# A change to a kernel

A Trainium2 kernel in raw Bass for eight cores. Each change is traced through the code before it is run; then its result is given, and at the end why.

## The inputs

From the reference program:

~~~python
D_MODEL = 1024
BATCH = 4
SEQ = 8192
DEPTH = 1
CHUNK = 64
MIX_WIDTH = D_MODEL
CONV_WIDTH = D_MODEL // 2
CONV_HEADS = 8
CONV_K = 31
GMLP_WIDTH = D_MODEL // 2
GMLP_HEADS = 8
GMLP_HEAD_DIM = GMLP_WIDTH // GMLP_HEADS
GMLP_CHUNK = 2 * CHUNK
IN_WIDTH = 2 * CONV_WIDTH + 2 * GMLP_WIDTH
D_FF = 2816
FFN_CONV_K = 3
NORM_EPS = 1e-6
LN_EPS = 1e-5
kernel_name = "hybrid_conformer_gmlp_convffn_block"
def setup_inputs(seed: int = 0) -> dict:
    key = jax.random.key(seed)
    ks = jax.random.split(key, 24)
    f32 = jnp.float32
    nrm = lambda k, s, scale: jax.random.normal(k, s, f32) * scale
    L = DEPTH
    return {
        "x": jax.random.normal(ks[0], (BATCH, SEQ, D_MODEL), f32),
        "mix_norm_g": 1.0 + nrm(ks[1], (L, D_MODEL), 0.02),
        "w_in": nrm(ks[2], (L, D_MODEL, IN_WIDTH), D_MODEL ** -0.5),
        "b_in": nrm(ks[3], (L, IN_WIDTH), 0.02),
        "conv_a_w": nrm(ks[4], (L, CONV_K, CONV_WIDTH), CONV_K ** -0.5),
        "conv_a_b": nrm(ks[5], (L, CONV_WIDTH), 0.02),
        "ln_a_g": 1.0 + nrm(ks[6], (L, CONV_WIDTH), 0.02),
        "ln_a_b": nrm(ks[7], (L, CONV_WIDTH), 0.02),
        "ln_b_g": 1.0 + nrm(ks[8], (L, GMLP_WIDTH), 0.02),
        "ln_b_b": nrm(ks[9], (L, GMLP_WIDTH), 0.02),
        "w_spatial": nrm(ks[10], (L, GMLP_HEADS, GMLP_CHUNK, GMLP_CHUNK), GMLP_CHUNK ** -0.5),
        "b_spatial": 1.0 + nrm(ks[11], (L, GMLP_HEADS, GMLP_CHUNK), 0.02),
        "w_out": nrm(ks[12], (L, MIX_WIDTH, D_MODEL), MIX_WIDTH ** -0.5),
        "ffn_norm_g": 1.0 + nrm(ks[13], (L, D_MODEL), 0.02),
        "w_up": nrm(ks[14], (L, D_MODEL, 2 * D_FF), D_MODEL ** -0.5),
        "conv_f_w": nrm(ks[15], (L, FFN_CONV_K, 2 * D_FF), FFN_CONV_K ** -0.5),
        "conv_f_b": nrm(ks[16], (L, 2 * D_FF), 0.02),
        "w_down": nrm(ks[17], (L, D_FF, D_MODEL), D_FF ** -0.5),
        "final_norm_g": 1.0 + nrm(ks[18], (D_MODEL,), 0.02),
    }
~~~

## The kernel

This version passes the check below. Parts that the changes do not touch are left out, as marked.

~~~python
import numpy as np
from contextlib import ExitStack
import concourse.bass as bass
import concourse.mybir as mybir
from concourse.bass_utils import run_bass_kernel_spmd
F32 = mybir.dt.float32
BF16 = mybir.dt.bfloat16
AF = mybir.ActivationFunctionType
ALU = mybir.AluOpType
NCORES = 8
D = 1024
SEQ = 8192
TOK = 4096
HALO = 128
TT = 512
NT = TOK // TT
DFF = 2816
NFC = DFF // 128
KD = D // 128
RMS_EPS = 1e-6
LN_EPS = 1e-5
NSLOT = 4
# ... lines 23 to 26 left out
C_BIN = 24
C_CB = 36
C_LAG = 40
C_LAB = 44
C_CFW = 48
# ... lines 32 to 42 stand in the diff
def tile_len(ti):
# ... lines 44 to 81 stand in the diff
        return stage[2]
    if stage[0] == "invv":
        return 3
    if stage[0] == "up":
        return 6 + stage[2]
# ... lines 87 to 89 left out
def bank_plan(order):
# ... lines 91 to 94 left out
    def take(label, hold=False):
        for _ in range(8):
            b = state["next"]
            state["next"] = (b + 1) % 8
            if b not in held:
                if hold:
                    held.add(b)
                count[b] += 1
                plan[label] = (b, count[b])
                return
        raise RuntimeError("all banks are held")
    for stage in order:
        kind = stage[0]
        if kind == "bsp":
# ... lines 109 to 115 stand in the diff
                take(stage + (e,))
        elif kind == "invv":
            for s in range(tile_len(stage[1]) // 128):
                take(stage + (s,))
        elif kind == "sp":
            for ch in range(4):
                take(stage + (ch,))
        elif kind == "conv":
            take(stage)
        elif kind == "st2":
# ... lines 126 to 139 left out
        elif kind == "dn":
            _, ti, sw, gi = stage
# ... lines 142 to 158 left out
def build_nc():
    nc = bass.Bass("TRN2", target_bir_lowering=False)
    dt = nc.dram_tensor
    xT = dt("xT", [D, HALO + TOK], F32, kind="ExternalInput").ap()
    w_in = dt("w_in", [D, 2048], F32, kind="ExternalInput").ap()
    w_out = dt("w_out", [D, D], F32, kind="ExternalInput").ap()
    w_up = dt("w_up", [D, 2 * DFF], F32, kind="ExternalInput").ap()
    w_down = dt("w_down", [DFF, D], F32, kind="ExternalInput").ap()
    vecs_d = dt("vecs", [128, NV], F32, kind="ExternalInput").ap()
    tiles_d = dt("tiles", [128, 2, 512], F32, kind="ExternalInput").ap()
# ... lines 169 to 174 stand in the diff
    xT_v = xT.rearrange("(k p) t -> p k t", p=128)
    outT_v = outT.rearrange("(k p) t -> p k t", p=128)
    w_in_v = w_in.rearrange("(k p) e -> p k e", p=128)
    w_out_v = w_out.rearrange("(k p) e -> p k e", p=128)
    w_up_v = w_up.rearrange("(k p) e -> p k e", p=128)
    w_dn_v = w_down.rearrange("(c p) e -> p c e", p=128)
    order = stage_order()
    plan = bank_plan(order)
    norm_no = {s[1:]: m for m, s in enumerate(x for x in order if x[0] == "sq")}
    uses = [s for s in order if unit_of(s) is not None]
    use_no = {s: n for n, s in enumerate(uses)}
# ... lines 186 to 190 left out
    for n, s in enumerate(uses):
        u, slot = unit_of(s), n % NSLOT
        if first_use[u] == n:
            cast_total[slot] += 64 if 6 <= u < 17 else 16
            keep_total[slot] += 16
            filled.append(cast_total[slot])
        else:
            load_total[slot] += 16
            filled.append(load_total[slot])
        kept.append(keep_total[slot])
# ... lines 201 to 207 stand in the diff
        o_done = [sem(f"o_done{k}") for k in range(KD)]
        full = [sem(f"ps_full{b}") for b in range(8)]
        free = [sem(f"ps_free{b}") for b in range(8)]
        p_zero = sem("p_zero")
        d_const = sem("d_const")
        d_wsm = sem("d_wsm")
        d_lbb = sem("d_lbb")
        d_diag = sem("d_diag")
        s_shift = sem("s_shift")
        a_sq = sem("a_sq")
        a_rstd = sem("a_rstd")
        d_y = sem("d_y")
        d_yh = sem("d_yh")
        a_gv = sem("a_gv")
        d_bn = sem("d_bn")
        a_rsb = sem("a_rsb")
        d_vln = sem("d_vln")
        d_sgu = sem("d_sgu")
        d_cev = sem("d_cev")
        d_var = sem("d_var")
        a_ra = sem("a_ra")
        d_lna = sem("d_lna")
        a_silu = sem("a_silu")
        a_up = sem("a_up")
        d_hist = sem("d_hist")
        d_v0 = sem("d_v0")
        p_add = sem("p_add")
# ... lines 235 to 244 stand in the diff
        a = sb("a", [128, 4, 31 + TT], BF16)
        ash = sb("ash", [128, 16, TT + 28], BF16)
        cu = sb("cu", [128, 4, TT], F32)
        vt = sb("vt", [128, 4, 512], F32)
        vln = sb("vln", [128, 4, 512], BF16)
        lbb = [vln[:, i, :] for i in range(2)]
        lbv = vt[:, 2, :]
# ... lines 252 to 260 stand in the diff
        bbuf = [sb(f"bb{i}", [128, TT], F32) for i in range(2)]
        ed = [sb(f"ed{i}", [128, NFC, 2, 2], F32) for i in range(2)]
# ... lines 263 to 272 stand in the diff
        bst = sb("bst", [128, 4, 6], F32)
        bag = sb("bag", [128, 4, 2], F32)
        rsb = sb("rsb", [128, 4], F32)
        psb = [es.enter_context(nc.psum_tensor(f"ps{i}", [128, 512], F32)) for i in range(8)]
        block = es.enter_context(nc.Block())
        vcol = lambda c: vecs[:, c:c + 1]
        bank = lambda label: psb[plan[label][0]]
        full_of = lambda label: (full[plan[label][0]], plan[label][1])
        free_of = lambda label: (free[plan[label][0]], plan[label][1])
        fsem = lambda label: full[plan[label][0]]
        rsem = lambda label: free[plan[label][0]]
        slot_w = lambda n: ring[n % NSLOT][:].rearrange("p (k e) -> p k e", k=KD)
# ... lines 285 to 292 stand in the diff
            if u < 4:
                return [(rv, w_in_v[:, :, IN_COLS[u]:IN_COLS[u] + 512])]
            if u < 6:
                return [(rv, w_out_v[:, :, (u - 4) * 512:(u - 3) * 512])]
            if u < 17:
                pairs = []
                for pr in range(2):
                    c0 = (2 * (u - 6) + pr) * 128
                    pairs.append((rv[:, :, 2 * pr * 128:(2 * pr + 1) * 128], w_up_v[:, :, c0:c0 + 128]))
                    pairs.append((rv[:, :, (2 * pr + 1) * 128:(2 * pr + 2) * 128], w_up_v[:, :, DFF + c0:DFF + c0 + 128]))
                return pairs
            sw, gi = divmod(u - 17, 3)
            f0, n = DN_GROUPS[gi]
# ... lines 306 to 313 left out
        dn_read = sem("dn_read")
        @block.tensor
        def _(pe):
# ... lines 317 to 323 left out
            for stage in order:
# ... lines 325 to 328 left out
                if kind == "bsp":
                    pe.wait_ge(d_lbb, 2)
                    pe.wait_ge(d_wsm, 8)
# ... lines 332 to 339 left out
                elif kind == "stat":
                    _, which, ti = stage
# ... lines 342 to 345 left out
                    pe.wait_ge(a_sq, m * KD + KD)
                    group(stage, [(onesm[:], mx[:, k, 0:T]) for k in range(KD)], bank(stage)[:, 0:T])
                elif kind == "in":
                    _, ti, u = stage
                    T = tile_len(ti)
                    w = slot_w(n)
                    if u == 0:
                        pe.wait_ge(d_y, norm_no["g1", ti] * KD + KD)
# ... lines 354 to 361 left out
                elif kind == "sp":
# ... lines 363 to 365 left out
                    for ch in range(4):
# ... lines 367 to 369 left out
                        for s in range(nsub):
                            for hh in range(2):
                                c0 = ch * 128 + hh * 64
# ... lines 373 to 375 left out
                elif kind == "conv":
                    _, ti, ch = stage
                    T = tile_len(ti)
                    if ti == 0:
                        pe.wait_ge(d_diag, 1)
# ... lines 381 to 389 left out
                elif kind == "st2":
                    ti = stage[1]
                    T = tile_len(ti)
                    for ch in range(4):
                        pe.wait_ge(*free_of(("conv", ti, ch)))
                    group(("mean", ti), [(ones5[:], y1[:, ch, 0:T]) for ch in range(4)], bank(("mean", ti))[:, 0:T])
                    group(("msq", ti), [(ones5[:], y1[:, 4 + ch, 0:T]) for ch in range(4)], bank(("msq", ti))[:, 0:T])
                elif kind == "out":
                    _, ti, u = stage
# ... lines 399 to 405 left out
                elif kind == "up":
                    _, ti, j = stage
                    w = slot_w(n)
                    if j == 0:
                        pe.wait_ge(d_y, norm_no["g2", ti] * KD + KD)
                        if ti == 1:
                            pe.wait_ge(d_yh, 1)
                    for pr in range(2):
# ... lines 414 to 418 left out
                        if ti == 1:
                            b, use = plan[("yh", jj)]
                            if use > 1:
                                pe.wait_ge(free[b], use - 1)
                            for v, wf in ((0, wg), (1, wv)):
                                for k in range(KD):
                                    mm = pe.matmul(psb[b][:, 2 * v:2 * v + 2], wf(k), yh[:, k, :], start=k == 0, stop=k == KD - 1)
                            mm.then_inc(full[b], 1)
                elif kind == "dn":
                    _, ti, sw, gi = stage
                    f0, cnt = DN_GROUPS[gi]
# ... lines 430 to 437 stand in the diff
                            pe.wait_ge(free[b], use - 1)
                        for c in range(cnt):
                            mm = pe.matmul(psb[b][:, :], rv[:, c, i * 128:(i + 1) * 128], g[:, f0 + c, :],
                                           start=f0 + c == 0, stop=f0 + c == NFC - 1)
                        if gi == 2 and i < 3:
                            mm.then_inc(full[b], 1)
                    if gi < 2:
# ... lines 445 to 448 left out
        def _(act):
            def gate_tail(ti, jj):
                ag = acc[set_of(ti, jj)][0]
                act.wait_ge(p_add, up_no(ti, jj) + 1)
                act.activation(out=ag[:, 2:TT], in_=ag[:, 2:TT], func=AF.Silu).then_inc(a_gate, 1)
            for stage in order:
                kind = stage[0]
                if kind == "sq":
                    _, which, ti = stage
                    T = tile_len(ti)
                    m = norm_no[which, ti]
                    if m > 0:
# ... lines 461 to 468 stand in the diff
                        if which == "g2":
# ... lines 470 to 483 stand in the diff
                    act.activation(out=st_r[:, 0:T], in_=bank(label)[:, 0:T], func=AF.Ln, bias=vcol(C_EPSR),
                                   scale=1.0).then_inc(rsem(label), 1)
                    act.wait_ge(*free_of(label))
                    act.activation(out=st_r[:, 0:T], in_=st_r[:, 0:T], func=AF.Exp, scale=-0.5).then_inc(a_rstd, 1)
                elif kind == "in" and stage[2] in (0, 2):
                    _, ti, u = stage
                    T = tile_len(ti)
                    for e in range(4):
# ... lines 492 to 499 stand in the diff
                            act.wait_ge(*free_of(("in", ti, 1, e)))
                            act.activation(out=cu[:, e, 0:T], in_=bank(label)[:, 0:T], func=AF.Gelu,
                                           bias=vcol(C_BIN + 8 + e), scale=1.0).then_inc(rsem(label), 1)
                elif kind == "invv":
                    ti = stage[1]
                    for s in range(tile_len(ti) // 128):
                        act.wait_ge(*free_of(stage + (s,)))
                        act.activation(out=vt[:, s, :], in_=vt[:, s, :], func=AF.Gelu).then_inc(a_gv, 1)
                elif kind == "vln":
# ... lines 509 to 517 left out
                elif kind == "conv":
                    _, ti, ch = stage
                    T = tile_len(ti)
                    act.wait_ge(*full_of(stage))
                    act.wait_ge(d_sgu, ti * 4 + ch + 1)
                    src = bank(stage)[:, 0:T]
# ... lines 524 to 527 left out
                elif kind == "lna":
                    ti = stage[1]
                    T = tile_len(ti)
                    act.wait_ge(*free_of(("msq", ti)))
                    if ti > 0:
                        act.wait_ge(d_lna, 8 * ti)
                    act.activation(out=st_ra[:, 0:T], in_=st_t[:, 0:T], func=AF.Ln, bias=vcol(C_EPSL), scale=1.0).then_inc(a_ra, 1)
                    act.wait_ge(a_ra, 2 * ti + 1)
                    act.activation(out=st_ra[:, 0:T], in_=st_ra[:, 0:T], func=AF.Exp, scale=-0.5).then_inc(a_ra, 1)
                    for ch in range(4):
                        act.wait_ge(d_lna, 8 * ti + 2 * ch + 2)
                        act.activation(out=mx[:, ch, 0:T], in_=cu[:, ch, 0:T], func=AF.Silu, bias=vcol(C_LAB + ch),
                                       scale=vcol(C_LAG + ch)).then_inc(a_silu, 1)
                elif kind == "up":
                    _, ti, j = stage
                    for jj in (2 * j, 2 * j + 1):
                        no = up_no(ti, jj)
                        ag, av = acc[set_of(ti, jj)]
                        gate, val = ("gate", ti, jj), ("val", ti, jj)
                        if ti == 1:
                            act.wait_ge(*full_of(("yh", jj)))
                            act.activation(out=hist[:, jj, :, 0:2], in_=bank(("yh", jj))[:, 0:4].rearrange("p (a b) -> p a b", a=2),
                                           func=AF.Identity, bias=0.0, scale=vcol(C_HM)).then_inc(rsem(("yh", jj)), 1)
                        act.wait_ge(*full_of(gate))
                        if no >= 2:
                            act.wait_ge(p_add, no - 1)
                        if no >= NSET:
                            act.wait_ge(p_g, no - NSET + 1)
                        act.activation(out=ag[:, 2:TT], in_=bank(gate)[:, 2:TT], func=AF.Identity,
                                       bias=vcol(C_CFB + jj), scale=vcol(C_CFW + 88 + jj))
                        act.activation(out=bbuf[jj % 2][:, 2:TT], in_=bank(gate)[:, 1:TT - 1], func=AF.Identity, bias=0.0,
                                       scale=vcol(C_CFW + 44 + jj)).then_inc(a_up, 1)
                        act.wait_ge(*full_of(val))
                        act.activation(out=av[:, 2:TT], in_=bank(val)[:, 2:TT], func=AF.Identity,
                                       bias=vcol(C_CFB + NFC + jj), scale=vcol(C_CFW + 88 + NFC + jj)).then_inc(a_up, 1)
                        if jj > 0:
                            gate_tail(ti, jj - 1)
# ... lines 565 to 580 stand in the diff
                    dve.tensor_copy(out=lbb[0], in_=lbv).then_inc(d_lbb, 1)
                    dve.wait_ge(d_lbb, 1)
                    dve.tensor_tensor(out=lbb[1], in0=lbv, in1=lbb[0], op=ALU.subtract).then_inc(d_lbb, 1)
                    dve.wait_ge(*full_of(stage))
# ... lines 585 to 610 stand in the diff
                elif kind == "in" and stage[2] == 1:
                    ti = stage[1]
                    T = tile_len(ti)
                    if ti == 0:
                        dve.wait_ge(p_zero, 1)
                    if ti > 0:
                        dve.wait_ge(d_cev, ti)
                    for e in range(4):
                        label = stage + (e,)
                        dve.wait_ge(*free_of(("in", ti, 0, e)))
                        dve.wait_ge(*full_of(label))
                        dve.scalar_tensor_tensor(out=a[:, e, 30:30 + T], in0=bank(label)[:, 0:T], scalar=vcol(C_BIN + e),
                                                 in1=cu[:, e, 0:T], op0=ALU.add, op1=ALU.mult).then_inc(rsem(label), 1)
                elif kind == "invv":
                    ti = stage[1]
                    for s in range(tile_len(ti) // 128):
# ... lines 627 to 634 stand in the diff
                        dve.wait_ge(d_bn, 2 * no + 1)
                        dve.bn_aggr(out=bag[:, s, :], in_=bst[:, s, :]).then_inc(d_bn, 1)
                elif kind == "vln":
                    ti = stage[1]
                    dve.wait_ge(a_rsb, 2 * ti + 2)
                    for s in range(tile_len(ti) // 128):
                        dve.tensor_scalar(out=vln[:, s, :], in0=vt[:, s, :], scalar1=bag[:, s, 0:1], scalar2=rsb[:, s:s + 1],
                                          op0=ALU.subtract, op1=ALU.mult).then_inc(d_vln, 1)
                elif kind == "sp":
# ... lines 644 to 646 left out
                    for ch in range(4):
                        label = stage + (ch,)
                        dve.wait_ge(*full_of(label))
                        if ch == 0:
                            dve.wait_ge(*free_of(("bsp",)))
                        else:
                            dve.wait_ge(d_sgu, ti * 4 + ch)
                        dve.scalar_tensor_tensor(out=st_t[:, 0:T].rearrange("p (s t) -> p s t", t=128),
# ... lines 655 to 657 left out
                                                 op0=ALU.mult, op1=ALU.add).then_inc(rsem(label), 1)
                        dve.wait_ge(*free_of(label))
                        dve.wait_ge(*free_of(("in", ti, 2, ch)))
                        dve.tensor_tensor(out=mx[:, 4 + ch, 0:T], in0=st_t[:, 0:T], in1=cu[:, ch, 0:T], op=ALU.mult).then_inc(d_sgu, 1)
                elif kind == "cev":
# ... lines 663 to 665 left out
                    dve.tensor_scalar(out=a[:, :, 0:30], in0=a[:, :, T:T + 30], scalar1=vcol(C_HM if ti == 0 else C_ONE),
                                      scalar2=None, op0=ALU.mult).then_inc(d_cev, 1)
                elif kind == "lna":
# ... lines 669 to 671 left out
                    dve.wait_ge(*full_of(mean))
                    dve.tensor_copy(out=st_mu[:, 0:T], in_=bank(mean)[:, 0:T]).then_inc(rsem(mean), 1)
                    dve.wait_ge(*free_of(mean))
                    dve.tensor_tensor(out=st_t[:, 0:T], in0=st_mu[:, 0:T], in1=st_mu[:, 0:T], op=ALU.mult).then_inc(d_var, 1)
                    dve.wait_ge(d_var, ti + 1)
                    dve.wait_ge(*full_of(msq))
                    dve.tensor_tensor(out=st_t[:, 0:T], in0=bank(msq)[:, 0:T], in1=st_t[:, 0:T], op=ALU.subtract).then_inc(rsem(msq), 1)
                    for ch in range(4):
                        dve.wait_ge(*free_of(("conv", ti, ch)))
                        dve.tensor_tensor(out=cu[:, ch, 0:T], in0=cu[:, ch, 0:T], in1=st_mu[:, 0:T], op=ALU.subtract).then_inc(d_lna, 1)
                        dve.wait_ge(d_lna, 8 * ti + 2 * ch + 1)
                        dve.wait_ge(a_ra, 2 * ti + 2)
                        dve.tensor_tensor(out=cu[:, ch, 0:T], in0=cu[:, ch, 0:T], in1=st_ra[:, 0:T], op=ALU.mult).then_inc(d_lna, 1)
                elif kind == "out":
                    _, ti, u = stage
# ... lines 687 to 693 stand in the diff
                    _, ti, j = stage
                    for jj in (2 * j, 2 * j + 1):
                        no = up_no(ti, jj)
                        h0 = 4 * (ti - 1)
                        ag, av = acc[set_of(ti, jj)]
                        gate, val = ("gate", ti, jj), ("val", ti, jj)
                        gp, vp = bank(gate), bank(val)
                        ends = lambda p: p[:, 0:TT].rearrange("p (a b) -> p a b", b=2)[:, 0:TT // 2:TT // 2 - 1, :]
                        kept_cols = lambda v: hist[:, jj, v, h0 + 2:h0 + 6].rearrange("p (a b) -> p a b", b=2)
                        dve.wait_ge(a_up, 2 * no + 1)
                        dve.tensor_copy(out=kept_cols(0), in_=ends(gp)).then_inc(d_hist, 1)
                        dve.scalar_tensor_tensor(out=ag[:, 2:TT], in0=gp[:, 0:TT - 2], scalar=vcol(C_CFW + jj), in1=ag[:, 2:TT],
                                                 op0=ALU.mult, op1=ALU.add).then_inc(rsem(gate), 1)
                        dve.wait_ge(a_up, 2 * no + 2)
                        dve.tensor_copy(out=kept_cols(1), in_=ends(vp)).then_inc(d_hist, 1)
                        dve.scalar_tensor_tensor(out=av[:, 2:TT], in0=vp[:, 0:TT - 2], scalar=vcol(C_CFW + NFC + jj), in1=av[:, 2:TT],
                                                 op0=ALU.mult, op1=ALU.add).then_inc(d_v0, 1)
                        dve.wait_ge(d_v0, no + 1)
# ... lines 712 to 744 stand in the diff
        @block.gpsimd
        def _(pool):
            def gate_mul(ti, jj):
                ag, av = acc[set_of(ti, jj)]
                pool.wait_ge(a_gate, up_no(ti, jj) + 1)
                pool.wait_ge(*free_of(("val", ti, jj)))
                if jj == 0 and ti > 1:
                    pool.wait_ge(*full_of(("dn", ti - 1, 7)))
                pool.tensor_tensor(out=g[:, jj, 2:TT], in0=ag[:, 2:TT], in1=av[:, 2:TT], op=ALU.mult).then_inc(p_g, 1)
            pool.memset(a[:], 0.0).then_inc(p_zero, 1)
            loaded = 0
            for stage in order:
                kind = stage[0]
                n = use_no.get(stage)
                while n is not None and loaded < min(n + NSLOT, len(uses)):
                    u = unit_of(uses[loaded])
                    if first_use[u] == loaded:
# ... lines 762 to 764 left out
                        for dst, src in load_pairs(u, loaded % NSLOT):
                            pool.dma_start(out=dst, in_=src).then_inc(w_cast[loaded % NSLOT], 16)
                    loaded += 1
                if kind == "up":
                    _, ti, j = stage
                    for jj in (2 * j, 2 * j + 1):
                        ag = acc[set_of(ti, jj)][0]
                        pool.wait_ge(*free_of(("gate", ti, jj)))
                        pool.tensor_tensor(out=ag[:, 2:TT], in0=ag[:, 2:TT], in1=bbuf[jj % 2][:, 2:TT], op=ALU.add).then_inc(p_add, 1)
                        if jj > 0:
                            gate_mul(ti, jj - 1)
                        if jj == NFC - 1:
                            gate_mul(ti, jj)
# ... lines 778 to 784 stand in the diff
                kind = stage[0]
                n = use_no.get(stage)
                while n is not None and loaded < min(n + NSLOT, len(uses)):
                    u = unit_of(uses[loaded])
                    slot = loaded % NSLOT
                    if first_use[u] == loaded:
                        sp.wait_ge(w_cast[slot], filled[loaded])
                        sp.dma_start(out=scr[u], in_=ring[slot][:]).then_inc(w_kept[slot], 16)
                    else:
                        sp.wait_ge(*unit_read(loaded - NSLOT))
                        if kept[loaded - NSLOT]:
                            sp.wait_ge(w_kept[slot], kept[loaded - NSLOT])
                        sp.wait_ge(w_kept[first_use[u] % NSLOT], kept[first_use[u]])
                        sp.dma_start(out=ring[slot][:], in_=scr[u]).then_inc(w_full[slot], 16)
                    loaded += 1
                if kind == "shift":
                    ti = stage[1]
                    T = tile_len(ti)
                    if ti == 0:
                        sp.wait_ge(p_zero, 1)
                    else:
                        sp.wait_ge(d_cev, ti)
                        sp.wait_ge(*full_of(("conv", ti - 1, 3)))
                    for e in range(4):
                        sp.wait_ge(*free_of(("in", ti, 1, e)))
                    by_chunk = ash[:].rearrange("p (c j) w -> p c j w", j=4)
                    for r in range(4):
                        for j in range(4):
# ... lines 813 to 833 stand in the diff
def _host_inputs(x, mix_norm_g, w_in, b_in, conv_a_w, conv_a_b, ln_a_g, ln_a_b, ln_b_g, ln_b_b,
                 w_spatial, b_spatial, w_out, ffn_norm_g, w_up, conv_f_w, conv_f_b, w_down, final_norm_g):
    f = lambda v: np.asarray(v, dtype=np.float32)
    x = f(x)
    col = lambda v, n: f(v).reshape(n, 128).T
    vecs = np.zeros((128, NV), np.float32)
    vecs[:, C_G1:C_G1 + 8] = col(mix_norm_g[0], 8)
    vecs[:, C_G2:C_G2 + 8] = col(ffn_norm_g[0], 8)
    vecs[:, C_G3:C_G3 + 8] = col(final_norm_g, 8)
    vecs[:, C_BIN:C_BIN + 12] = col(f(b_in[0])[:1536], 12)
    vecs[:, C_CB:C_CB + 4] = col(conv_a_b[0], 4)
    vecs[:, C_LAG:C_LAG + 4] = col(ln_a_g[0], 4)
    vecs[:, C_LAB:C_LAB + 4] = col(ln_a_b[0], 4)
    cfw = f(conv_f_w[0])
    for tap in range(3):
        vecs[:, C_CFW + tap * 44:C_CFW + (tap + 1) * 44] = col(cfw[tap], 44)
    vecs[:, C_CFB:C_CFB + 44] = col(conv_f_b[0], 44)
    vecs[:, C_LBG:C_LBG + 4] = col(ln_b_g[0], 4)
    vecs[:, C_ONE] = 1.0
    vecs[:, C_EPSR] = RMS_EPS
    vecs[:, C_EPSL] = LN_EPS
# ... lines 855 to 861 stand in the diff
    wsT = np.ascontiguousarray(f(w_spatial[0]).transpose(2, 0, 1))
    maskT = np.triu(np.ones((128, 128), np.float32))
    bsr = np.repeat(f(b_spatial[0]), 64, axis=0).reshape(4, 128, 128).transpose(1, 0, 2)
    common = {
# ... lines 866 to 872 stand in the diff
        b, half = divmod(c, 2)
        t0 = half * TOK
        xt = np.zeros((D, HALO + TOK), np.float32)
        xt[:, HALO:] = x[b, t0:t0 + TOK, :].T
        v = vecs.copy()
        if half:
# ... lines 879 to 885 left out
def kernel(**inputs):
# ... lines 887 to 890 left out
    for c in range(NCORES):
        b, half = divmod(c, 2)
        out[b, half * TOK:(half + 1) * TOK, :] = res.results[c]["outT"].T
    return out
~~~

## The check

Each version is built for the chip and then run in the instruction-level simulator with its race detector on. The run must end, and the outputs must be finite and agree with the reference within bounds. A version can fail by a data race, a semaphore race, a deadlock, NaN or inf, wrong values, a read of memory that it has not written, or a refusal by the build. The simulator fills memory that was never written with NaN and refuses most reads of bytes that still belong to an earlier tile.

## Change 1, to the kernel above

~~~diff
--- before.py
+++ after.py
@@ -32,11 +32,12 @@
 C_CFB = 180
 C_HM = 224
 C_ONE = 225
-C_CAW = 226
-C_LBG = C_CAW + 128
+C_LBG = 226
 C_EPSR = C_LBG + 4
 C_EPSL = C_EPSR + 1
 NV = C_EPSL + 1
+NX = 3
+EDGES = ((0, 8), (8, 16), (16, 22))
 IN_COLS = {0: 512, 1: 0, 2: 1024, 3: 1536}
 DN_GROUPS = ((0, 8), (8, 8), (16, 6))
 G_COL = {"g1": C_G1, "g2": C_G2, "g3": C_G3}
@@ -44,38 +45,73 @@
     return HALO if ti == 0 else TT
 def tile_col(ti):
     return 0 if ti == 0 else HALO + (ti - 1) * TT
-def mixer_order(ti):
-    head = [("sq", "g1", ti), ("stat", "g1", ti), ("y", "g1", ti)]
-    mid = [("in", ti, 0), ("in", ti, 1), ("in", ti, 2), ("shift", ti), ("invv", ti), ("vln", ti), ("cev", ti), ("sp", ti),
-           ("conv", ti, 0), ("conv", ti, 1), ("conv", ti, 2), ("conv", ti, 3), ("st2", ti), ("lna", ti), ("out", ti, 4), ("out", ti, 5)]
-    tail = [("sq", "g2", ti), ("stat", "g2", ti), ("y", "g2", ti)]
-    return head + mid + tail
-MIX_SLOTS = (4, 5, 5, 6, 6, 7, 7, 7, 7, 9, 9, 9, 9, 10, 10, 11, 11, 13, 13, 14, 14, 15)
+def norm_order(which, ti):
+    return [("sq", which, ti), ("stat", which, ti), ("y", which, ti, 0), ("y", which, ti, 1)]
+def front_order(ti):
+    return norm_order("g1", ti) + [("in", ti, 0), ("in", ti, 1), ("in", ti, 2), ("shift", ti), ("invv", ti), ("vln", ti), ("cev", ti)]
+def back_order(ti):
+    return [("sp", ti)] + [("conv", ti, ch) for ch in range(4)] + [("st2", ti), ("lna", ti), ("out", ti, 4), ("out", ti, 5)]
+def load_x(ti):
+    return [("lx", ti, part) for part in range(4)]
 def stage_order():
-    order = [("lx", 0, 0, 8), ("lx", 1, 0, 8)]
-    halo = mixer_order(0)
-    order += halo[:4] + [("bsp",), ("diag",)] + halo[4:]
-    order += [("yh",), ("lx", 2, 0, 8)]
-    order += mixer_order(1)
+    order = load_x(0) + load_x(1)
+    halo = front_order(0)
+    order += halo[:5] + [("bsp",), ("diag",)] + halo[5:] + back_order(0) + norm_order("g2", 0) + [("yh",)]
+    order += load_x(2) + load_x(3)
+    order += front_order(1) + back_order(1) + norm_order("g2", 1)
     for ti in range(1, NT + 1):
         between = {}
-        if ti > 1:
-            between.setdefault(0, []).append(("sq", "g3", ti - 1))
-            between.setdefault(1, []).extend([("stat", "g3", ti - 1), ("y", "g3", ti - 1)])
-            if ti + 1 <= NT:
-                between[1] += [("lx", ti + 1, 0, 4), ("lx", ti + 1, 4, 8)]
-            for i, slot in enumerate((3, 4, 5, 6)):
-                between.setdefault(slot, []).append(("store", ti - 1, (i, 4 + i)))
-        if ti + 1 <= NT:
-            for stage, slot in zip(mixer_order(ti + 1), MIX_SLOTS):
-                between.setdefault(slot, []).append(stage)
+        def put(slot, *stages):
+            between.setdefault(slot, []).extend(stages)
+        nxt, far = ti + 1, ti + 2
+        if ti == 1:
+            n1 = norm_order("g1", 2)
+            put(0, *n1, ("in", 2, 0))
+            put(1, ("in", 2, 1))
+            put(2, ("in", 2, 2), ("shift", 2))
+            put(3, ("invv", 2), ("vln", 2), ("cev", 2))
+        else:
+            n3 = norm_order("g3", ti - 1)
+            put(0, n3[0])
+            put(1, n3[1], n3[2])
+            put(2, n3[3])
+            for i in range(4):
+                put(3 + i, ("store", ti - 1, (2 * i, 2 * i + 1)))
+            if far <= NT:
+                for i, stage in enumerate(load_x(far)):
+                    put(7 + i, stage)
+            if nxt <= NT:
+                put(1, ("vln", nxt))
+                put(2, ("cev", nxt))
+        if nxt <= NT:
+            put(5, ("sp", nxt))
+            put(6, ("conv", nxt, 0), ("conv", nxt, 1))
+            put(7, ("conv", nxt, 2), ("conv", nxt, 3))
+            put(8, ("st2", nxt), ("lna", nxt))
+            put(10, ("out", nxt, 4))
+            put(11, ("out", nxt, 5))
+            n2 = norm_order("g2", nxt)
+            if far <= NT:
+                n1 = norm_order("g1", far)
+                put(12, n1[0])
+                put(12, n1[1], n1[2], n1[3], n2[0])
+                put(13, n2[1], ("in", far, 0))
+                put(14, n2[2], n2[3], ("in", far, 1))
+                put(15, ("in", far, 2), ("shift", far))
+                put(16, ("invv", far))
+            else:
+                put(12, n2[0])
+                put(13, n2[1])
+                put(14, n2[2], n2[3])
         units = [("up", ti, j) for j in range(11)] + [("dn", ti, sw, gi) for sw in range(2) for gi in range(3)]
         for slot, stage in enumerate(units):
+            if slot in (5, 9, 11):
+                order.append(("edgemul", ti, {5: 0, 9: 1, 11: 2}[slot]))
             order.append(stage)
-            if stage[0] == "up" and stage[2] == 10:
-                order.append(("edge", ti))
+            if slot in (3, 7, 10):
+                order.append(("edge", ti, {3: 0, 7: 1, 10: 2}[slot]))
             order += between.get(slot, [])
-    order += [("sq", "g3", NT), ("stat", "g3", NT), ("y", "g3", NT), ("store", NT, tuple(range(KD)))]
+    order += norm_order("g3", NT) + [("store", NT, tuple(range(KD)))]
     return order
 def unit_of(stage):
     if stage[0] in ("in", "out"):
@@ -109,7 +145,7 @@
             take(stage)
         elif kind == "stat":
             take(stage, hold=True)
-        elif kind == "y":
+        elif kind == "y" and stage[3] == 0:
             held.discard(plan[("stat", stage[1], stage[2])][0])
         elif kind == "in":
             for e in range(4):
@@ -169,6 +205,7 @@
     wsT_d = dt("wsT", [128, 8, 128], F32, kind="ExternalInput").ap()
     mask_d = dt("maskT", [128, 128], F32, kind="ExternalInput").ap()
     bs_d = dt("bs", [128, 4, 128], F32, kind="ExternalInput").ap()
+    taps_d = dt("taps", [128, 128], F32, kind="ExternalInput").ap()
     ident_d = dt("ident", [128, 32], F32, kind="ExternalInput").ap()
     outT = dt("outT", [D, TOK], F32, kind="ExternalOutput").ap()
     scr = dt("scr", [NUNIT, 128, SLOT_EL], BF16, kind="Internal").ap()
@@ -201,7 +238,7 @@
     with ExitStack() as es:
         sem = lambda name: es.enter_context(nc.semaphore(name))
         cst = sem("cst")
-        x_in = [[sem(f"x_in{i}_{k}") for k in range(2)] for i in range(2)]
+        x_in = [sem(f"x_in{i}") for i in range(NX)]
         w_cast = [sem(f"w_cast{i}") for i in range(NSLOT)]
         w_full = [sem(f"w_full{i}") for i in range(NSLOT)]
         w_kept = [sem(f"w_kept{i}") for i in range(NSLOT)]
@@ -235,10 +272,11 @@
         a_gate = sem("a_gate")
         p_g = sem("p_g")
         d_edge = sem("d_edge")
+        d_edgemul = sem("d_edgemul")
         a_edge = sem("a_edge")
         sb = lambda name, shape, dtp: es.enter_context(nc.sbuf_tensor(name, shape, dtp))
         ring = [sb(f"ring{i}", [128, SLOT_EL], BF16) for i in range(NSLOT)]
-        xbuf = [sb(f"xb{i}", [128, KD, TT], F32) for i in range(2)]
+        xbuf = [sb(f"xb{i}", [128, KD, TT], F32) for i in range(NX)]
         y = sb("y", [128, KD, TT], BF16)
         y1 = sb("y1", [128, KD, TT], BF16)
         mx = sb("mx", [128, KD, TT], BF16)
@@ -252,9 +290,7 @@
         bs = vt[:, 3, :].rearrange("p (c t) -> p c t", c=4)
         wsT = vt[:, 0:2, :].rearrange("p a (b c) -> p (a b) c", c=128)
         st_r = sb("st_r", [128, TT], F32)
-        st_mu = sb("st_mu", [128, TT], F32)
-        st_t = sb("st_t", [128, TT], F32)
-        st_ra = sb("st_ra", [128, TT], F32)
+        st_mu, st_t, st_ra = vt[:, 1, :], vt[:, 2, :], vt[:, 3, :]
         g = sb("g", [128, NFC, TT], BF16)
         acc = [[sb(f"acc{i}{j}", [128, TT], F32) for j in range(2)] for i in range(NSET)]
         hist = sb("hist", [128, NFC, 2, 2 + 4 * NT], F32)
@@ -263,10 +299,11 @@
         bsp = sb("bsp", [128, 4, 128], F32)
         yh = sb("yh", [128, KD, 2], BF16)
         diag = sb("diag", [128, 128, 32], BF16)
-        maskT = sb("mask_s", [128, 128], F32)
+        maskT = acc[0][0][:, 0:128]
+        ident = acc[0][1][:, 0:32]
+        taps = acc[1][0][:, 0:128]
         wsm = sb("wsm", [128, 8, 128], BF16)
         tiles = sb("tiles_s", [128, 512], F32)
-        ident = sb("ident_s", [128, 32], F32)
         vecs = sb("vecs_s", [128, NV], F32)
         onesm = sb("onesm", [128, 128], BF16)
         ones5 = sb("ones5", [128, 128], BF16)
@@ -285,8 +322,6 @@
         up_no = lambda ti, jj: (ti - 1) * NFC + jj
         set_of = lambda ti, jj: up_no(ti, jj) % NSET
         vt_no = lambda ti: 0 if ti == 0 else 1 + (ti - 1) * 4
-        def final_tile(ti, k):
-            return cu[:, k, 0:TT] if k < 4 else vt[:, k - 4, 0:TT]
         def load_pairs(u, slot):
             r = ring[slot]
             rv = r[:].rearrange("p (k e) -> p k e", k=KD)
@@ -430,8 +465,7 @@
                     rv = ring[n % NSLOT][:, 0:cnt * 512].rearrange("p (c e) -> p c e", c=cnt)
                     if sw == 0:
                         pe.wait_ge(p_g, up_no(ti, f0 + cnt - 1) + 1)
-                    if sw == 0 and gi == 0:
-                        pe.wait_ge(d_edge, 7 * ti)
+                        pe.wait_ge(d_edgemul, 3 * (ti - 1) + gi + 1)
                     for i in range(4):
                         b, use = plan[("dn", ti, sw * 4 + i)]
                         if gi == 0 and use > 1:
@@ -461,8 +495,7 @@
                         before = [x for x in norm_no if norm_no[x] == m - 1][0]
                         act.wait_ge(*full_of(("stat",) + before))
                     if which == "g1":
-                        act.wait_ge(x_in[ti % 2][0], 16 * (ti // 2 + 1))
-                        act.wait_ge(x_in[ti % 2][1], 16 * (ti // 2 + 1))
+                        act.wait_ge(x_in[ti % NX], 64 * (ti // NX + 1))
                     if which == "g2":
                         act.wait_ge(*full_of(("out", ti, 7)))
                     for k in range(KD):
@@ -470,14 +503,14 @@
                             act.wait_ge(*free_of(("out", ti, k)))
                         if which == "g3":
                             act.wait_ge(*free_of(("dn", ti, k)))
-                        act.activation(out=mx[:, k, 0:T], in_=xbuf[ti % 2][:, k, 0:T], func=AF.Square).then_inc(a_sq, 1)
-                elif kind == "y":
-                    _, which, ti = stage
+                        act.activation(out=mx[:, k, 0:T], in_=xbuf[ti % NX][:, k, 0:T], func=AF.Square).then_inc(a_sq, 1)
+                elif kind == "y" and stage[3] == 0:
+                    _, which, ti, _ = stage
                     T = tile_len(ti)
                     m = norm_no[which, ti]
                     label = ("stat", which, ti)
                     if m == 0:
-                        act.wait_ge(cst, 16 * 7)
+                        act.wait_ge(cst, 16 * 8)
                     else:
                         act.wait_ge(d_y, m * KD)
                     act.wait_ge(*full_of(label))
@@ -492,8 +525,6 @@
                         label = stage + (e,)
                         act.wait_ge(*full_of(label))
                         if u == 0:
-                            if ti >= 3:
-                                act.wait_ge(o_done[e], 16 * (ti - 2))
                             act.activation(out=cu[:, e, 0:T], in_=bank(label)[:, 0:T], func=AF.Sigmoid,
                                            bias=vcol(C_BIN + 4 + e), scale=1.0).then_inc(rsem(label), 1)
                         else:
@@ -565,16 +596,17 @@
                         if jj == NFC - 1:
                             gate_tail(ti, jj)
                 elif kind == "edge":
-                    ti = stage[1]
-                    act.wait_ge(d_edge, 7 * (ti - 1) + 6)
-                    act.activation(out=ed[1][:, :, 0, :], in_=ed[0][:, :, 0, :], func=AF.Silu).then_inc(a_edge, 1)
+                    _, ti, grp = stage
+                    f0, f1 = EDGES[grp]
+                    act.wait_ge(d_edge, 18 * (ti - 1) + 6 * grp + 6)
+                    act.activation(out=ed[1][:, f0:f1, 0, :], in_=ed[0][:, f0:f1, 0, :], func=AF.Silu).then_inc(a_edge, 1)
         @block.vector
         def _(dve):
             dve.memset(onesm[:], 1.0 / D).then_inc(d_const, 1)
             dve.memset(ones5[:], 1.0 / 512).then_inc(d_const, 1)
-            dve.wait_ge(cst, 16 * 7)
+            dve.wait_ge(cst, 16 * 8)
             for h in range(8):
-                dve.tensor_tensor(out=wsm[:, h, :], in0=wsT[:, h, :], in1=maskT[:], op=ALU.mult).then_inc(d_wsm, 1)
+                dve.tensor_tensor(out=wsm[:, h, :], in0=wsT[:, h, :], in1=maskT, op=ALU.mult).then_inc(d_wsm, 1)
             for stage in order:
                 kind = stage[0]
                 if kind == "bsp":
@@ -585,26 +617,25 @@
                     dve.tensor_tensor(out=bsp[:], in0=bank(stage)[:, :].rearrange("p (c t) -> p c t", c=4), in1=bs,
                                       op=ALU.add).then_inc(rsem(stage), 1)
                 elif kind == "diag":
-                    dve.tensor_tensor(out=diag[:], in0=vecs[:, C_CAW:C_CAW + 128].unsqueeze(2).to_broadcast([128, 128, 32]),
-                                      in1=ident[:].unsqueeze(1).to_broadcast([128, 128, 32]), op=ALU.mult).then_inc(d_diag, 1)
+                    dve.tensor_tensor(out=diag[:], in0=taps.unsqueeze(2).to_broadcast([128, 128, 32]),
+                                      in1=ident.unsqueeze(1).to_broadcast([128, 128, 32]), op=ALU.mult).then_inc(d_diag, 1)
                 elif kind == "y":
-                    _, which, ti = stage
+                    _, which, ti, half = stage
                     T = tile_len(ti)
                     m = norm_no[which, ti]
                     dve.wait_ge(a_rstd, m + 1)
-                    for k in range(KD):
+                    for k in range(4 * half, 4 * half + 4):
+                        src = xbuf[ti % NX][:, k, 0:T]
                         if which == "g3":
-                            dst = final_tile(ti, k)
+                            dst = src
                             dve.wait_ge(*free_of(("dn", ti, k)))
-                            if ti > 1:
-                                dve.wait_ge(o_done[k], 16 * (ti - 1))
                         elif which == "g1":
                             dst = y1[:, k, 0:T]
                         else:
                             dst = y[:, k, 0:T]
                             dve.wait_ge(*free_of(("out", ti, k)))
-                        dve.scalar_tensor_tensor(out=dst, in0=xbuf[ti % 2][:, k, 0:T], scalar=vcol(G_COL[which] + k),
-                                                 in1=st_r[:, 0:T], op0=ALU.mult, op1=ALU.mult).then_inc(d_y, 1)
+                        dve.scalar_tensor_tensor(out=dst, in0=src, scalar=vcol(G_COL[which] + k), in1=st_r[:, 0:T],
+                                                 op0=ALU.mult, op1=ALU.mult).then_inc(d_y, 1)
                 elif kind == "yh":
                     dve.wait_ge(d_y, norm_no["g2", 0] * KD + KD)
                     dve.tensor_copy(out=yh[:], in_=y[:, :, HALO - 2:HALO]).then_inc(d_yh, 1)
@@ -627,8 +658,6 @@
                         label = stage + (s,)
                         no = vt_no(ti) + s
                         dve.wait_ge(*full_of(label))
-                        if ti >= 3:
-                            dve.wait_ge(o_done[4 + s], 16 * (ti - 2))
                         dve.tensor_tensor(out=vt[:, s, :], in0=bank(label)[:, :], in1=tiles[:], op=ALU.add).then_inc(rsem(label), 1)
                         dve.wait_ge(a_gv, no + 1)
                         dve.bn_stats(out=bst[:, s, :], in_=vt[:, s, :]).then_inc(d_bn, 1)
@@ -687,7 +716,7 @@
                     T = tile_len(ti)
                     for dc in range((u - 4) * 4, (u - 4) * 4 + 4):
                         label = ("out", ti, dc)
-                        dst = xbuf[ti % 2][:, dc, 0:T]
+                        dst = xbuf[ti % NX][:, dc, 0:T]
                         dve.wait_ge(*full_of(label))
                         dve.tensor_tensor(out=dst, in0=dst, in1=bank(label)[:, 0:T], op=ALU.add).then_inc(rsem(label), 1)
                 elif kind == "up":
@@ -712,33 +741,39 @@
                         dve.scalar_tensor_tensor(out=av[:, 2:TT], in0=vp[:, 1:TT - 1], scalar=vcol(C_CFW + 44 + NFC + jj),
                                                  in1=av[:, 2:TT], op0=ALU.mult, op1=ALU.add).then_inc(rsem(val), 1)
                 elif kind == "edge":
-                    ti = stage[1]
+                    _, ti, grp = stage
+                    f0, f1 = EDGES[grp]
                     h0 = 4 * (ti - 1)
-                    e0 = 7 * (ti - 1)
-                    taps = lambda tap: (vecs[:, C_CFW + tap * 44:C_CFW + tap * 44 + 44].rearrange("p (v j) -> p j v", v=2)
-                                        .unsqueeze(3).to_broadcast([128, NFC, 2, 2]))
-                    bias = vecs[:, C_CFB:C_CFB + 44].rearrange("p (v j) -> p j v", v=2).unsqueeze(3).to_broadcast([128, NFC, 2, 2])
-                    raw = lambda tap: hist[:, :, :, h0 + tap:h0 + tap + 2]
-                    dve.wait_ge(d_hist, 2 * NFC * ti)
+                    e0 = 18 * (ti - 1) + 6 * grp
+                    spread = lambda c: (vecs[:, c:c + 44].rearrange("p (v j) -> p j v", v=2)[:, f0:f1, :]
+                                        .unsqueeze(3).to_broadcast([128, f1 - f0, 2, 2]))
+                    raw = lambda tap: hist[:, f0:f1, :, h0 + tap:h0 + tap + 2]
+                    e_sum, e_term = ed[0][:, f0:f1, :, :], ed[1][:, f0:f1, :, :]
+                    dve.wait_ge(d_hist, 2 * NFC * (ti - 1) + 2 * f1)
                     if ti == 1:
-                        dve.wait_ge(*free_of(("yh", NFC - 1)))
-                    dve.tensor_tensor(out=ed[0][:], in0=raw(0), in1=taps(0), op=ALU.mult).then_inc(d_edge, 1)
+                        dve.wait_ge(*free_of(("yh", f1 - 1)))
+                    dve.tensor_tensor(out=e_sum, in0=raw(0), in1=spread(C_CFW), op=ALU.mult).then_inc(d_edge, 1)
                     for tap in (1, 2):
                         if tap == 2:
                             dve.wait_ge(d_edge, e0 + 3)
-                        dve.tensor_tensor(out=ed[1][:], in0=raw(tap), in1=taps(tap), op=ALU.mult).then_inc(d_edge, 1)
+                        dve.tensor_tensor(out=e_term, in0=raw(tap), in1=spread(C_CFW + 44 * tap), op=ALU.mult).then_inc(d_edge, 1)
                         dve.wait_ge(d_edge, e0 + 2 * tap)
-                        dve.tensor_tensor(out=ed[0][:], in0=ed[0][:], in1=ed[1][:], op=ALU.add).then_inc(d_edge, 1)
+                        dve.tensor_tensor(out=e_sum, in0=e_sum, in1=e_term, op=ALU.add).then_inc(d_edge, 1)
                     dve.wait_ge(d_edge, e0 + 5)
-                    dve.tensor_tensor(out=ed[0][:], in0=ed[0][:], in1=bias, op=ALU.add).then_inc(d_edge, 1)
-                    dve.wait_ge(d_edge, e0 + 6)
-                    dve.wait_ge(a_edge, ti)
-                    dve.tensor_tensor(out=g[:, :, 0:2], in0=ed[1][:, :, 0, :], in1=ed[0][:, :, 1, :], op=ALU.mult).then_inc(d_edge, 1)
+                    dve.tensor_tensor(out=e_sum, in0=e_sum, in1=spread(C_CFB), op=ALU.add).then_inc(d_edge, 1)
+                elif kind == "edgemul":
+                    _, ti, grp = stage
+                    f0, f1 = EDGES[grp]
+                    no = 3 * (ti - 1) + grp + 1
+                    dve.wait_ge(d_edge, 6 * no)
+                    dve.wait_ge(a_edge, no)
+                    dve.tensor_tensor(out=g[:, f0:f1, 0:2], in0=ed[1][:, f0:f1, 0, :], in1=ed[0][:, f0:f1, 1, :],
+                                      op=ALU.mult).then_inc(d_edgemul, 1)
                 elif kind == "dn" and stage[3] == 2:
                     _, ti, sw, _ = stage
                     for dc in range(sw * 4, sw * 4 + 4):
                         label = ("dn", ti, dc)
-                        dst = xbuf[ti % 2][:, dc, 0:TT]
+                        dst = xbuf[ti % NX][:, dc, 0:TT]
                         dve.wait_ge(*full_of(label))
                         dve.wait_ge(*free_of(("out", ti, dc)))
                         dve.tensor_tensor(out=dst, in0=dst, in1=bank(label)[:, :], op=ALU.add).then_inc(rsem(label), 1)
@@ -778,7 +813,7 @@
         @block.sync
         def _(sp):
             for dst, src in ((vecs[:], vecs_d), (tiles[:], tiles_d[:, 0, :]), (lbv, tiles_d[:, 1, :]), (wsT, wsT_d),
-                             (maskT[:], mask_d), (bs, bs_d), (ident[:], ident_d)):
+                             (maskT, mask_d), (bs, bs_d), (ident, ident_d), (taps, taps_d)):
                 sp.dma_start(out=dst, in_=src).then_inc(cst, 16)
             loaded = 0
             for stage in order:
@@ -813,21 +848,21 @@
                             sp.dma_start(out=by_chunk[32 * r:32 * r + 32, :, j, 0:T + 28],
                                          in_=a[32 * j:32 * j + 32, :, r:r + T + 28]).then_inc(s_shift, 16)
                 elif kind == "lx":
-                    _, ti, k0, k1 = stage
+                    _, ti, part = stage
                     T, c0 = tile_len(ti), tile_col(ti)
-                    if ti == 2:
+                    k = 2 * part
+                    if ti == NX:
                         sp.wait_ge(d_y, norm_no["g2", 0] * KD + KD)
-                    if ti > 2:
-                        sp.wait_ge(d_y, norm_no["g3", ti - 2] * KD + KD)
-                    for half in range(k0 // 4, k1 // 4):
-                        sp.dma_start(out=xbuf[ti % 2][:, 4 * half:4 * half + 4, 0:T],
-                                     in_=xT_v[:, 4 * half:4 * half + 4, c0:c0 + T]).then_inc(x_in[ti % 2][half], 16)
+                    if ti > NX:
+                        sp.wait_ge(o_done[k], 16 * (ti - NX))
+                        sp.wait_ge(o_done[k + 1], 16 * (ti - NX))
+                    sp.dma_start(out=xbuf[ti % NX][:, k:k + 2, 0:T], in_=xT_v[:, k:k + 2, c0:c0 + T]).then_inc(x_in[ti % NX], 16)
                 elif kind == "store":
                     _, ti, ks = stage
                     oc = (ti - 1) * TT
                     for k in ks:
                         sp.wait_ge(d_y, norm_no["g3", ti] * KD + k + 1)
-                        sp.dma_start(out=outT_v[:, k, oc:oc + TT], in_=final_tile(ti, k)).then_inc(o_done[k], 16)
+                        sp.dma_start(out=outT_v[:, k, oc:oc + TT], in_=xbuf[ti % NX][:, k, :]).then_inc(o_done[k], 16)
             for k in range(KD):
                 sp.wait_ge(o_done[k], 16 * NT)
     return nc
@@ -855,7 +890,7 @@
     caw = f(conv_a_w[0])
     taps = np.zeros((32, 512), np.float32)
     taps[:31] = caw
-    vecs[:, C_CAW:C_CAW + 128] = taps.reshape(8, 4, 16, 32).transpose(1, 3, 2, 0).reshape(128, 128)
+    taps = np.ascontiguousarray(taps.reshape(8, 4, 16, 32).transpose(1, 3, 2, 0).reshape(128, 128))
     tiles = np.empty((128, 2, 512), np.float32)
     tiles[:, 0, :] = f(b_in[0])[None, 1536:2048]
     tiles[:, 1, :] = f(ln_b_b[0])[None, :]
@@ -866,7 +901,7 @@
         "w_in": np.ascontiguousarray(f(w_in[0])), "w_out": np.ascontiguousarray(f(w_out[0])),
         "w_up": np.ascontiguousarray(f(w_up[0])), "w_down": np.ascontiguousarray(f(w_down[0])),
         "tiles": tiles, "wsT": wsT, "maskT": maskT, "bs": np.ascontiguousarray(bsr),
-        "ident": np.tile(np.eye(32, dtype=np.float32), (4, 1)),
+        "taps": taps, "ident": np.tile(np.eye(32, dtype=np.float32), (4, 1)),
     }
     in_maps = []
     for c in range(NCORES):
~~~

### Trace

1. The hunks, in order.
 - Constants: `C_CAW` leaves `vecs`; `NX = 3` and `EDGES` appear.
 - `stage_order`: mixer split into front and back; "y" gains a half index; "edge" becomes three groups plus "edgemul"; "lx" becomes four parts; the g1 norm of tile `ti+2` now sits at slot 12.
 - `bank_plan`: the stat bank is released at y half 0.
 - `taps` input; `x_in` becomes one semaphore per buffer; `d_edgemul` is new; `xbuf` has three buffers.
 - `st_mu, st_t, st_ra` alias `vt[1..3]`; `maskT`, `ident`, `taps` alias `acc`.
 - `final_tile` goes; g3 writes in place in `xbuf`, and the `o_done` waits of ACT and DVE go.
 - PE dn waits on `d_edgemul`; ACT and DVE edge code, `lx`, `store` and the host `taps` follow.

2. Constants load. Eight DMAs increment `cst`, and both waits are `16 * 8`. Is `acc` overwritten while mask, ident or taps are still needed? DVE reads them for `wsm` and `diag` in the prologue. ACT first writes `acc` in up(1), after `full_of(gate)`. That PE work waits for `d_y` of g2 tile 1, which DVE increments later than `diag` in its FIFO. Closed.

3. Space per partition. Rings 32768, xbuf 49152, y/y1/mx 24576, a 4344, ash 17280, cu 8192, vt 8192, vln 4096, st_r 2048, g 22528, hist 5984, bbuf 4096, ed 704, bsp 2048, yh 32, diag 8192, wsm 2048, tiles 2048, vecs 928, ones 512, small 144: 199912 bytes. Each acc set adds 4096, and `NSET` is in a part left out. Three sets give 212200, below the about 208 KiB that the Trainium skill's SBUF page leaves usable; two give 208104. `set_of` needs no more than these for what is printed. No refusal can be shown.

4. Loads. For tile 3, `x_in[0]` reaches 64 with tile 0 and 128 with tile 3; ACT waits `64 * (3 // 3 + 1)` = 128. Each wait needs all four DMAs of its tile. Can tile 3 increments help meet the wait for 64? SP issues tile 3 after `d_y` of g2 tile 0, which follows that wait through the tile's own norm. Tile 4 waits `o_done[k] >= 16`, the store of tile 1 out of `xbuf[1]`; that store follows g3, hence every reader. Closed, and the DMA page's demand for the full count is met.

5. In-place g3. `dst = src` is written after `a_rstd`, so after the eight squares ACT read; the store waits `d_y ... + k + 1`. Tile 8 in `xbuf[2]` waits the store of tile 5, count `16 * 5`. Closed.

6. Aliases in `vt`. vln reads `vt[2]` before DVE writes `st_t` in sp, behind PE's sp, which consumes vln. ACT writes `st_ra` = `vt[3]` in lna, after `free_of(msq)`, later on DVE than vln. invv of the next tile comes at slot 16, after DVE consumed `st_ra` in lna at slot 8. For the halo, lbv, wsT and bs are read by DVE before invv. Closed.

7. Edges. For ti = 1, group 0: `d_hist` needs 16, reached after up 3, and edge stands behind slot 3. Six `d_edge` increments bring 6, 12, 18; ACT waits the same totals. Edgemul stands before slots 5, 9, 11, behind its ACT Silu in every order, and waits `a_edge >= no`. dn gi waits `3 * (ti - 1) + gi + 1`: 1, 2, 3. For ti = 8 the last is 24. The write to `g[:, f0:f1, 0:2]` at slot 5 follows DVE's wait for the previous tile's dn banks. Closed.

8. Norm numbering. sq order is g3(ti-1) at slot 0, g1(ti+2) at 12, g2(ti+1) at 12; the y order is the same, g1 y before g2 y. The `d_y` counts agree. `st_r` is guarded by `d_y >= m * KD`. Closed.

9. `mx` at slot 12. The buffer has two uses: the squares (`out=mx[:, k, 0:T]`) and the mixer result, written by lna (`mx[:, ch, 0:T]`) and sp (`mx[:, 4 + ch, 0:T]`), which the "out" matmuls consume. The new order for ti = 1 (nxt 2, far 3) is: up 10, edge 2, out(2,4), edgemul 2, dn(1,0,0), out(2,5), dn(1,0,1), sq g1 3, stat g1 3, y, sq g2 2. Before, a g1 square always followed the g2 norm of the preceding mixer tile, whose sq waits `full_of(("out", ti, 7))`. Here g1 3 goes first. What holds ACT back?

10. ACT's waits in that sq, all printed: `full_of(("stat",) + before)`, where before is g1 2, finished at slot 0; `x_in[0] >= 128`, met by loads issued in the prologue. The out wait applies `if which == "g2"`, and the per-k waits only to g2 and g3. So none names out(2,*).

11. Do ACT's earlier waits imply it? ACT has no work in out or dn. Its last instruction before this sq is the Silu of edge 2, behind `d_edge >= 18`; DVE gives that before its out(2,4) work. The `gate_tail` and `full_of(val)` waits concern up 10, which precedes out(2,4) on PE as well. Nothing orders ACT behind either out stage. The PE lines of out that are left out (399 to 405) could at most make PE wait for ACT or DVE; a wait there on this later sq's `a_sq` would be for a different tile's norm, and the stat that uses it comes after.

12. Timing by hand. After up 10, PE runs out(2,4), then dn(1,0,0), held until `d_edgemul` 1 and `p_g` of chunk 7, and then out(2,5), reading `mx`. ACT after the edge Silu starts eight squares of tile 3 into `mx[:, 0..7]` at once. They meet out(2,4) or precede out(2,5). The Trainium skill's overview states that engines run in parallel and that unsynced access to the same memory is a hazard. PE's `a_sq` wait in stat covers only write-before-read of the squares, not this overwrite.

13. Does it recur? far ≤ 8 holds for ti 1 to 6, so six times. If ACT is early, out(2,5) also multiplies squares instead of mixer output, which would give wrong values; the unordered pair itself is what the detector meets first.

14. Remaining places. `y1`: g1 y at slot 12 writes it after PE's stat, which follows st2's reads on PE. `cu`: in(far,0) at slot 13 follows ACT's own lna, and ACT's `full_of` wait for stat g1, behind PE's `a_sq` wait, proves that lna complete. `y`: g2 y follows stat g2, after all up matmuls on PE. `SP`: each lx stands behind its stores in SP order. No cycle appears.

15. Weighing. The loads, edges and aliases close. The early g1 square into `mx` has no wait on PE's out matmuls on any schedule, so the pair is unordered in every run; wrong values are the consequence. The forecast is a data race on `mx` between ACT squares and PE reads, first at ti = 1, slot 12.

Verdict before the run: it fails with a data race (chance of passing: 4 in 100).

### Result

The version failed with a data race.

~~~text
RaceCondition: Single-core race (core 0)
WRITE(mx) without proper synchronization with prior op READ(mx) which is PE instruction #1753, but this WRITE is only synchronized with PE instructions through #1728.
Prior Instruction I-2039 :  PE Matmult out=[dt.float32@ps6_set:[[512, 128], [1, 512]]] in=[dt.bfloat16@mx_set:[[4096, 128], [1, 512]], dt.bfloat16@ring3_set+384:[[4096, 128], [1, 128]]] start_tensor_calc=True stop_tensor_calc=False tile_size=(128, 128) tile_position=(0, 0) 
Current Instruction I-9731 : ACT Activation out=[dt.bfloat16@mx_set:[[4096, 128], [1, 512]]] in=[dt.float32@xb0_set:[[4096, 128], [1, 512]], 0, 1, 0] func=ActivationFunctionType.Square  update:S[a_sq]++1
~~~

## Trying a fix

Steps 9 to 12 found it: I-9731 squares tile 3 (xb0) into mx chunk 0, while PE #1753 (I-2039) reads that chunk and ACT is synchronized only through #1728. The g1 square needs its own wait for the preceding mixer tile's last out group, since g2 no longer supplies it.

~~~diff
--- before.py
+++ after.py
@@ -497,4 +497,6 @@
                     if which == "g1":
                         act.wait_ge(x_in[ti % NX], 64 * (ti // NX + 1))
+                        if ti > 0:
+                            act.wait_ge(*full_of(("out", ti - 1, 7)))
                     if which == "g2":
                         act.wait_ge(*full_of(("out", ti, 7)))
~~~

PE issues its matmuls in order, so the count of ("out", ti - 1, 7) covers both out stages before any square lands in mx. For tiles 1 and 2 the wait repeats what g2 already gave. At slot 12 both out stages precede the square, and their inputs need only earlier ACT work, so no cycle appears. No buffer or semaphore is added. A second fault hidden by the first, or in left-out lines, is the main risk. Chance of passing: 85 in 100.

The patched version passed the check.

The pass confirms that the added wait orders the g1 squares behind the out reads of `mx`, and that nothing behind this fault stops the check; the patched version was not run on a chip. The patch cures the fault and keeps the new order. It gives up the overlap of those squares with the preceding mixer tile's out matmuls. For tiles 1 and 2 the wait repeats an order already there.

## Why change 1 failed

A buffer that one engine reads may be rewritten by another only where the write is ordered after the last read, by a wait of its own, by an earlier wait on the same engine or by a chain of waits. Before the change, ACT's own order put each later g1 square behind the preceding tile's g2 square, whose `act.wait_ge(*full_of(("out", ti, 7)))` protected `mx`. A chip could multiply squares instead of mixer output (not run).

The trace in hindsight. Steps 9 to 11 decided the case, and they hold. The recounted space sum of 199912 bytes, `x_in` 128, `d_hist` 16 and the six recurrences hold too. Step 3 assumed the slot size and left `NSET` open; step 11 noted the left-out out lines, and the message shows that they did not order the pair. The pass of the patched version settles, for the build and the simulator only, the doubts on space, aliases, edges and loads.

To carry over. When a reorder moves a stage ahead of another on the same engine, list the waits the moved stage had inherited from that neighbour, and check each shared scratch buffer it writes against readers on other engines.
